# A change to a kernel

A Trainium2 kernel in raw Bass. Each change is traced through the code before it is run; then its result is given, and at the end why.

## The inputs

From the reference program:

~~~python
D_MODEL = 1024
BATCH = 1
SEQ = 512
DEPTH = 2
N_A_LAYERS = max(1, DEPTH // 2)
N_B_LAYERS = DEPTH - N_A_LAYERS
SSM_GROUP = 16
SSM_GROUPS = D_MODEL // SSM_GROUP
SSM_STATE = 64
STEP_MIN = 1e-3
STEP_MAX = 1e-1
N_HEADS = 16
QK_NOPE_DIM = 64
QK_ROPE_DIM = 32
QK_DIM = QK_NOPE_DIM + QK_ROPE_DIM
V_DIM = 64
Q_LORA_RANK = 384
KV_LORA_RANK = 256
ROPE_THETA = 10000.0
Q_BLOCK = 128
D_FF = -(-8 * D_MODEL // (3 * 256)) * 256
EPS = 1e-6
NEG_INF = -1e30
HEAD_DIM = 64
D_MIX = D_MODEL
HA = (D_MIX // 2) // (2 * HEAD_DIM)
HB = (D_MIX // 4) // HEAD_DIM
HC = (D_MIX // 4) // HEAD_DIM
WA = HA * 2 * HEAD_DIM
WB = HB * HEAD_DIM
WC = HC * HEAD_DIM
ROT_DIM = HEAD_DIM // 4
ROPE_THETA_2 = 500000.0
LN_EPS = 1e-5
SUBLN_EPS = 1e-5
DEEPNORM_ALPHA = (2 * DEPTH) ** 0.25
DEEPNORM_BETA = (8 * DEPTH) ** -0.25
SPLIT_SIZES = (WA, WA, WA, WA, WB, WB, WB, HB, WB, WC, WC, WC, WC)
VALUE_SEGMENTS = (2, 6, 11)
D_IN = sum(SPLIT_SIZES)
_drawn_inputs = setup_inputs
def setup_inputs(seed=0):
    out = dict(first_inputs(seed))
    for name, value in second_inputs(seed + 1).items():
        if name != "x":
            out[name + "_2"] = value
    return out
def setup_inputs(seed=0):
    import zlib
    import numpy as np
    out = dict(_drawn_inputs(seed))
    spreads = {}
    factors = {'mix_norm': 5.955,
     'ffn_norm': 2.876,
     'ssm_lambda_re': 8.0,
     'ssm_b_re': 3.227,
     'ssm_b_im': 3.226,
     'ssm_c_re': 3.194,
     'ssm_c_im': 3.221,
     'kv_in_norm': 8.0,
     'mla_kv_a_norm': 8.0,
     'mla_k_nope_norm': 8.0,
     'mla_k_rope_norm': 8.0,
     'mla_q_a_norm': 8.0,
     'mla_q_nope_norm': 8.0,
     'mla_q_rope_norm': 8.0,
     'ln_in_g_2': 2.726,
     'b_forget_2': 52.044,
     'lambda_q1_2': 2.934,
     'lambda_k1_2': 2.923,
     'lambda_q2_2': 8.0,
     'lambda_k2_2': 2.732,
     'subln_g_2': 8.0}
    for name, (base, spread) in spreads.items():
        noise = np.random.default_rng([zlib.crc32(name.encode()), seed]).standard_normal(out[name].shape)
        drawn = base * np.exp(spread * noise) if base else spread * noise
        out[name] = jnp.asarray(drawn.astype(out[name].dtype))
    for name, factor in factors.items():
        out[name] = (out[name] * factor).astype(out[name].dtype)
    return out
~~~

## The kernel

This version passes the check below. Parts that the changes do not touch are left out, as marked.

~~~python
import math
from contextlib import ExitStack
import numpy as np
import concourse.bass as bass
from concourse import mybir
F32 = mybir.dt.float32
F32R = mybir.dt.float32r
I32 = mybir.dt.int32
ACT = mybir.ActivationFunctionType
ALU = mybir.AluOpType
AX = mybir.AxisListType.X
P = 128
S = 512
D = 1024
KD = D // P
QT = S // P
# ... lines 17 to 23 left out
NH, DN, DR, DV = 16, 64, 32, 64
KQ, KKV = 3, 2
# ... lines 26 to 38 left out
for _n, _w in (("mix0", KD), ("mix1", KD), ("ffn0", KD), ("ffn1", KD), ("kvin", KD), ("ln_in_g", KD), ("ln_in_b", KD),
               ("ln_g0", KD), ("ln_g1", KD), ("ln_b0", KD), ("ln_b1", KD), ("q_a", KQ), ("kv_a", KKV), ("q_even", 1),
               ("q_odd", 1), ("k_head", 1), ("k_rope", 1), ("subln0", 1), ("subln1", 1), ("bf0", 1), ("bf1", 1), ("inv_freq", 1), ("phase", 1)):
# ... lines 42 to 46 left out
for _n, _w in (("ident", P), ("ones", P), ("rotate", P), ("from_here", P), ("minus8", P), ("causal", P),
               ("strict", P), ("strict_bias", P), ("lag0", GK), ("cosA", S), ("sinA", S),
               ("mean_even", P), ("mean_odd", P), ("mean_pair", P), ("fold", P)):
    CON[_n] = (_at, _at + _w)
    _at += _w
NCON = _at
# ... lines 53 to 61 stand in the diff
        self.eng, self.sem, self.base, self.k = eng, sem, 0, 0
    def __call__(self, ins):
        self.k += 1
        ins.then_inc(self.sem, 1)
        self.eng.wait_ge(self.sem, self.base + self.k)
# ... lines 67 to 82 left out
        self.name, self.base, self.turns, self.pattern = name, base, turns, pattern
        self.rows, self.first_tile = rows, first_tile
# ... lines 85 to 92 left out
        self.nc, self.base, self.size, self.at = nc, base, size, 0
# ... lines 94 to 101 left out
def build(nc, x_in, pos, vec, con, ssm_par, ssm_b, ssm_c, ssm_d, w_in, w_glu, w_gu0, w_dn0, w_a, w_q, w_k, w_v, w_o, w_gu1, w_dn1,
          w_p0, w_out0, w_p1, w_out1, w_bf, lam_in, out):
    stages = {}
# ... lines 105 to 115 left out
        st = Stage(name, at, turns, pattern, w, first)
        stages[name] = st
# ... lines 118 to 120 left out
    tiles = {}
    n = 0
    for st in order:
        tiles[st.name] = n
        if st.name != "b" and st.name[:-1] not in ("v", "mixed"):
            n += st.turns * st.n // (3 if st.name.startswith("dn") else 1)
    KB = 1024
# ... lines 128 to 134 left out
    wh = everywhere.tensor("wh", [P, 2, KD * P], F32R)
    wl = everywhere.tensor("wl", [P, 2, KD * P], F32R)
# ... lines 137 to 148 left out
    T = common.tensor("T", [P, 4, S])
# ... lines 150 to 154 left out
    rest = (rest[0] + 24 * KB, rest[1] - 24 * KB)
    def const(name):
        return cons[:, CON[name][0]:CON[name][1]]
    def mean_of(name):
        n = ("mean_even", "mean_odd", "mean_pair", "fold").index(name)
# ... lines 160 to 165 stand in the diff
        return vecs[:, VEC[name] + k:VEC[name] + k + 1]
    ffn_mem = Region(nc, *rest)
    hidH = ffn_mem.tensor("hidH", [P, KF, S], F32R)
    hidL = ffn_mem.tensor("hidL", [P, KF, S], F32R)
    s5 = Region(nc, *rest)
# ... lines 171 to 188 left out
    core = Region(nc, shared.base, 32 * KB)
# ... lines 190 to 206 left out
    Vm = Region(nc, shared.base, 16 * KB).tensor("Vm", [P, QT, D])
# ... lines 208 to 211 left out
    kvH = mla.tensor("kvH", [P, KD, S], F32R)
    kvL = mla.tensor("kvL", [P, KD, S], F32R)
# ... lines 214 to 217 left out
    ropeT = mla.tensor("ropeT", [P, S])
# ... lines 219 to 222 left out
    qtab = [mla.tensor(f"qtab{s}", [P, S]) for s in range(2)]
# ... lines 224 to 257 left out
    def head_of(n):
        half = slice((n % 2) * HEAD, (n % 2 + 1) * HEAD)
# ... lines 260 to 272 left out
    with ExitStack() as ctx:
        sems = {}
        def sem(name):
            if name not in sems:
                sems[name] = ctx.enter_context(nc.semaphore(name))
            return sems[name]
        banks = [ctx.enter_context(nc.psum_tensor(f"bank{n}", [P, S], F32)) for n in range(8)]
        w_loaded = [sem(f"w_loaded{n}") for n in range(4)]
        w_high, w_split, w_used, evicted = sem("w_high"), sem("w_split"), sem("w_used"), sem("evicted")
        high_ready, h_ready, sq_ready, x_ready = sem("high_ready"), sem("h_ready"), sem("sq_ready"), sem("x_ready")
# ... lines 283 to 285 left out
        def _(sp):
            def load(st, i, u):
                kts, k0 = st.pattern[u]
                slot = (st.base + u) % 4
                sp.wait_ge(w_split, st.block(i, u) + 1)
# ... lines 291 to 296 left out
                rows = bass.ds(row, P) if not isinstance(row, int) else slice(row, row + P)
# ... lines 298 to 452 left out
        def _(act):
            def ahead(st, i, u, last):
                v = u + 2
                if v >= st.n:
                    v -= st.n
                    if not last:
                        i = i + 1
                    elif st.name in following:
                        st, i = following[st.name], 0
                    else:
                        return
                split_high(st, i, v)
# ... lines 465 to 471 left out
            def output_high(pair):
                act.wait_ge(sem("pair_out"), pair + 1)
                nc.scalar.activation(kvH[:, pair, :], banks[6][:, :], ACT.Copy).then_inc(sem("ot_high"), 1)
# ... lines 475 to 485 left out
            def inverse_root(o, bank, scale, made, eps=0):
                step(nc.scalar.activation(o, bank, ACT.Ln, scale=scale, bias=tiny[0:o.shape[0], eps:eps + 1]))
                nc.scalar.activation(o, o, ACT.Exp, scale=-0.5).then_inc(made, 1)
# ... lines 489 to 491 left out
            nc.scalar.activation(sm[:, SM["step"], :], par[:, 2, :], ACT.Exp).then_inc(sem("step_ready"), 1)
# ... lines 493 to 510 left out
            def copy_w(q):
                for h in range(4):
# ... lines 513 to 515 left out
                    nc.scalar.activation(WM[:, h // 2, (h % 2) * 4:(h % 2) * 4 + 4, :].rearrange("p a b -> p (a b)"),
                                         banks[4 + h % 2][:, :], ACT.Copy).then_inc(sem("w_ready"), 1)
# ... lines 518 to 541 left out
            def turned_high(q):
                for t in range(2):
                    k = 2 * q + t
                    act.wait_ge(sem("z_turned"), k + 1)
                    nc.scalar.activation(zH[:, k, :], z_bank(t)[:, :], ACT.Copy).then_inc(sem("z_high"), 1)
# ... lines 547 to 562 left out
            for i in range(st.turns):
                for u in range(st.n):
                    ahead(st, i, u, i == st.turns - 1)
                    if u % 2:
                        pair = 2 * i + u // 2
                        act.wait_ge(w_used, st.block(i, u) + 3)
# ... lines 569 to 572 left out
            def feed_forward(layer, n):
                deviation(n, 1.0 / D, 0)
                st = stages[f"gu{layer}"]
                def gate_up(i, last):
                    for u in range(st.n):
                        ahead(st, i, u, last)
                        if u % 2:
                            pair = 2 * i + u // 2 + 22 * layer
                            act.wait_ge(sem("gate_ready"), pair + 1)
                            nc.scalar.activation(T[:, 1, :], T[:, 0, :], ACT.Silu).then_inc(sem("silu_ready"), 1)
                            act.wait_ge(sem("hid_ready"), pair + 1)
                            nc.scalar.activation(hidH[:, bass.ds(2 * i + u // 2, 1), :].rearrange("p o n -> p (o n)"),
                                                 T[:, 3, :], ACT.Copy).then_inc(sem("hid_high"), 1)
# ... lines 586 to 589 left out
            def probs(H, s, j):
                act.wait_ge(sem("max_ready"), 4 * H + j + 1)
                act.wait_ge(sem("transposed"), 4 * H + j + 1)
                n = (j + 1) * P
                nc.scalar.activation(Pb[s][:, POFF[j]:POFF[j] + n], banks[j % 2][:, 0:n], ACT.Exp, scale=-1.0,
                                     bias=nmax[:, s, j:j + 1], accum_out=den[:, s, j:j + 1]).then_inc(sem("probs_ready"), 1)
            def down(name, n=None, gain=None):
                st = stages[name]
                for i in range(st.turns):
                    for u in range(st.n):
                        ahead(st, i, u, i == st.turns - 1)
                        if u % 3 == 2:
                            prepare(n, 4 * i + u // 3, gain, xH)
            feed_forward(0, 1)
            down("dn0", 2, "mix1")
            act.wait_ge(w_used, stages["a"].base + 2)
            for k in range(KD):
                nc.scalar.activation(kvH[:, k, :], xT[:, k, :], ACT.Identity, scale=column("kvin", k)).then_inc(sem("kv_high"), 1)
            deviation(2, 1.0 / D, 0)
            def latent_root(n):
                o, scale = ((qst[0], 1.0 / (KQ * P)), (qst[1], 1.0 / (KKV * P)), (root, 1.0))[n]
                act.wait_ge(sem("latstat_ready"), n + 1)
                inverse_root(o[:, :], banks[5 + n][:, :], scale, sem("latroot_ready"))
            def latent_high(n):
                act.wait_ge(sem("latnorm_ready"), n + 1)
# ... lines 615 to 626 stand in the diff
                    act.wait_ge(sem("angle_ready"), 2)
                    nc.scalar.activation(ropeT[:, :], ropeT[:, :], ACT.Sin).then_inc(sem("rope_table"), 1)
                    act.wait_ge(sem("rope_table"), 1)
# ... lines 630 to 638 stand in the diff
                act.wait_ge(w_used, st.base + u + 3)
                nc.scalar.activation(T[:, 0, :], banks[2][:, :], ACT.Square).then_inc(sem("qsq_ready"), 1)
            def key_squares(pair):
                u = AT_B["k", pair]
                act.wait_ge(w_used, st.base + u + 3)
                nc.scalar.activation(T[:, 2, :], banks[3][:, :], ACT.Square).then_inc(sem("ksq_ready"), 1)
            def query_root(h):
                act.wait_ge(sem("qstat_ready"), h + 1)
                inverse_root(R[:, :], banks[7][:, :], 1.0, sem("rq_ready"))
            def key_root(pair):
                act.wait_ge(sem("kstat_ready"), pair + 1)
                inverse_root(acc[:, :], banks[7][:, :], 1.0, sem("rk_ready"))
# ... lines 651 to 657 stand in the diff
                if pair >= 2:
                    act.wait_ge(sem("pair_out"), pair - 1)
                nc.scalar.activation(turned_probs(pair, s)[:, 0:j + 1, j * P:(j + 1) * P],
                                     banks[4 + j % 2][:, 0:(j + 1) * P].rearrange("p (k q) -> p k q", q=P), ACT.Copy)\
                  .then_inc(sem("turned_act"), 1)
            ahead(st, 0, 0, True)
            query_squares(0)
            ahead(st, 0, 1, True)
            key_squares(0)
            store_values(0)
            store_values(1)
            query_root(0)
            store_values(2)
# ... lines 671 to 704 stand in the diff
            st = stages["w_o"]
            for j in range(KD):
                ahead(st, j // 4, j % 4, j >= 4)
                prepare(3, j, "ffn1", xH)
            feed_forward(1, 3)
            ahead_only("dn1")
            def layer_norm(m, last=False):
                nc.scalar.preload_act_table_set("natural_log_exp_and_others")
                act.wait_ge(sem("ln_mean_made"), m + 1)
                nc.scalar.activation(sd[:, :], banks[7][:, :], ACT.Copy, scale=1.0 / D).then_inc(sem("ln_mean"), 1)
# ... lines 715 to 722 left out
                for k in range(KD):
                    act.wait_ge(sem("ln_scaled"), 8 * m + k + 1)
                    if last:
                        nc.scalar.activation(xT[:, k, :], xT[:, k, :], ACT.Identity, bias=column(shift, k)).then_inc(sem("ln_h"), 1)
                    else:
                        nc.scalar.activation(xH[:, k, :], xT[:, k, :], ACT.Identity, bias=column(shift, k)).then_inc(sem("ln_high"), 1)
            def evict(st, i, u, to, func=ACT.Copy):
                ahead(st, i, u, i == st.turns - 1)
                act.wait_ge(w_used, st.block(i, u) + 3)
                return nc.scalar.activation(to, banks[(tiles[st.name] + u) % 4][:, :], func)
            layer_norm(0)
            for layer in range(2):
                st = stages[f"qk{layer}"]
                for n in range(8):
                    ahead(st, n // 4, n % 4, n >= 4)
                    act.wait_ge(w_used, st.base + n + 3)
                    slot = n if n < 4 else n + 4
                    nc.scalar.activation(qk[:, slot, :], banks[(tiles[st.name] + n) % 4][:, :], ACT.Copy, scale=q_scale(slot))\
                      .then_inc(evicted, 1)
# ... lines 742 to 748 left out
                for n in range(8):
                    ahead(st, n // 4, n % 4, n >= 4)
                    if n % 4 == 3:
                        half = n // 4
                        act.wait_ge(w_used, st.base + n + 3)
                        for j in range(2):
                            nc.scalar.activation(Vall[:, j, half * S:(half + 1) * S], value_bank(layer, half, j), ACT.Copy)\
                              .then_inc(sem(f"v_stored{half}"), 1)
# ... lines 757 to 767 left out
                def evict_mixed(u):
                    ahead(mixed, u // 4, u % 4, u >= 12)
                    kind, slot = MIXED[u]
                    to = gates[:, slot, :] if kind == "gate" else qk[:, slot, :]
                    act.wait_ge(w_used, mixed.base + u + 3)
                    nc.scalar.activation(to, banks[2 + u % 2 if u < 12 else 7][:, :], ACT.Copy,
                                         scale=q_scale(slot) if kind == "qk" else 1.0).then_inc(sem("mixed_evicted"), 1)
                def copy_pair(h, j):
                    act.wait_ge(sem("shares_turned"), 32 * layer + 4 * h + j + 1)
                    act.wait_ge(sem("weighed"), 20 * layer + h)
                    nc.scalar.activation(PT[:, 0:j + 1, j * P:(j + 1) * P], banks[4 + j % 2][:, 0:(j + 1) * P].rearrange("p (k q) -> p k q", q=P),
                                         ACT.Copy).then_inc(sem("turned_copied"), 1)
# ... lines 780 to 801 left out
                def gated_high(f):
                    act.wait_ge(sem("gated"), 8 * layer + f + 1)
                    nc.scalar.activation(gH[:, f, :], T[:, f % 4, :], ACT.Copy).then_inc(sem("gated_high"), 1)
# ... lines 805 to 832 left out
                for h in range(4):
                    H = 4 * layer + h
# ... lines 835 to 866 left out
        def _(dve):
            step = Steps(dve, sem("dve_steps"))
            def ahead(st, i, u, last):
                v = u + 2
                if v >= st.n:
                    v -= st.n
                    if not last:
                        i = i + 1
                    elif st.name in following:
                        st, i = following[st.name], 0
                    else:
                        return
                split_low(st, i, v)
# ... lines 880 to 1062 left out
            def turned_low(q):
                for t in range(2):
                    k = 2 * q + t
                    dve.wait_ge(sem("z_high"), k + 1)
                    nc.vector.tensor_tensor(zL[:, k, :], z_bank(t)[:, :], zH[:, k, :].bitcast(F32), ALU.subtract).then_inc(h_ready, 1)
# ... lines 1068 to 1103 left out
            for i in range(st.turns):
                for u in range(st.n):
                    ahead(st, i, u, i == st.turns - 1)
                    if u % 2:
# ... lines 1108 to 1110 left out
                        dve.sem_inc(evicted, 2)
# ... lines 1112 to 1115 left out
            def feed_forward(layer, n):
                inverse(n)
                st = stages[f"gu{layer}"]
                def gate_up(i, last):
                    for u in range(st.n):
                        ahead(st, i, u, last)
                        dve.wait_ge(w_used, st.block(i, u) + 3)
                        pair = 2 * i + u // 2 + 22 * layer
                        if u % 2 == 0:
                            step(nc.vector.tensor_tensor(T[:, 0, :], bank(st, u), R[:, :], ALU.mult))
                            dve.sem_inc(evicted, 1)
# ... lines 1127 to 1129 left out
                        dve.sem_inc(evicted, 1)
# ... lines 1131 to 1141 left out
            for i in range(st.turns):
                for u in range(st.n):
                    ahead(st, i, u, i == st.turns - 1)
                    if u % 3 == 2:
                        j = 4 * i + u // 3
                        dve.wait_ge(w_used, st.block(i, u) + 3)
                        if j >= 4:
                            dve.wait_ge(x_ready, 8 * 1 + j - 3)
                        nc.vector.tensor_tensor(T[:, j % 4, :], bank(st, u // 3), xT[:, j, :], ALU.add).then_inc(sem("x_perm"), 1)
                        dve.wait_ge(sem("x_perm"), j + 1)
                        dve.sem_inc(evicted, 1)
                        prepare(2, j, "mix1", xH, xL)
            dve.sem_inc(sem("hid_used0"), 1)
            def row_least(h, j):
                s = h % 2
                dve.wait_ge(sem("scores_ready"), 4 * h + j + 1)
                nc.vector.tensor_reduce(nmax[:, s, j:j + 1], banks[j % 2][:, 0:(j + 1) * P], AX, ALU.min).then_inc(sem("max_ready"), 1)
# ... lines 1159 to 1172 left out
            for k in range(KD):
                dve.wait_ge(sem("kv_high"), k + 1)
                nc.vector.scalar_tensor_tensor(kvL[:, k, :], xT[:, k, :], column("kvin", k), kvH[:, k, :].bitcast(F32),
                                               ALU.mult, ALU.subtract).then_inc(sem("kv_low"), 1)
            inverse(2)
            def normalise(tiles_of):
                for n in tiles_of:
                    dve.wait_ge(sem("latroot_ready"), 1 if n < KQ else 2 if n < 5 else 3)
                    gain = column("q_a", n) if n < KQ else column("kv_a", n - KQ) if n < 5 else column("k_rope")
                    scale = qst[0] if n < KQ else qst[1] if n < 5 else root
                    nc.vector.scalar_tensor_tensor(latent(n), latent(n), gain, scale[:, :], ALU.mult, ALU.mult)\
                      .then_inc(sem("latnorm_ready"), 1)
                    dve.wait_ge(sem("latnorm_ready"), n + 1)
                for n in tiles_of:
                    if n < 5:
                        hi, lo = (cqH[:, n, :], cqL[:, n, :]) if n < KQ else (cvH[:, n - KQ, :], cvL[:, n - KQ, :])
                        dve.wait_ge(sem("lat_high"), n + 1)
# ... lines 1190 to 1198 stand in the diff
                dve.sem_inc(evicted, 1)
                if n == 2:
                    dve.wait_ge(sem("pos_loaded"), 16)
# ... lines 1202 to 1224 stand in the diff
                step(nc.vector.tensor_tensor(qst[s][:, :], banks[2][:, :], R[:, :], ALU.mult))
                dve.sem_inc(sem("q_used"), 1)
                nc.vector.tensor_tensor(qst[s][:, :], qst[s][:, :], qtab[s][:, :], ALU.mult).then_inc(sem("qk_ready"), 1)
            def head_keys(pair):
                dve.wait_ge(sem("rk_ready"), pair + 1)
                for s, rows in enumerate((top, bottom)):
                    step(nc.vector.scalar_tensor_tensor(kst[pair % 2][s][rows, :], banks[3][rows, :], vecs[rows, VEC["k_head"]:VEC["k_head"] + 1],
                                                        acc[rows, :], ALU.mult, ALU.mult))
                dve.sem_inc(sem("kv_used"), 1)
# ... lines 1234 to 1244 stand in the diff
            for h in range(NH):
                pair, s = h // 2, h % 2
# ... lines 1247 to 1254 stand in the diff
                    row_least(h + 1, 0)
# ... lines 1256 to 1271 stand in the diff
            def add_to_x(name, after):
                st = stages[name]
                blocks = 3 if name.startswith("dn") else 1
                for j in range(KD):
                    for b in range(blocks):
                        ahead(st, j // 4, j % 4 * blocks + b, j >= 4)
                    dve.wait_ge(w_used, st.block(j // 4, j % 4 * blocks + blocks - 1) + 3)
                    step(nc.vector.tensor_tensor(xT[:, j, :], bank(st, j % 4), xT[:, j, :], ALU.add))
                    dve.sem_inc(evicted, 1)
# ... lines 1281 to 1289 left out
            output_low(NH // 2 - 1)
# ... lines 1291 to 1301 left out
            def layer_norm(m, last=False):
                gain, shift = (("ln_in_g", "ln_g0", "ln_g1")[m], ("ln_in_b", "ln_b0", "ln_b1")[m])
                def low(k):
                    dve.wait_ge(sem("ln_high"), 8 * m + k + 1)
                    nc.vector.scalar_tensor_tensor(xL[:, k, :], xT[:, k, :], column(shift, k), xH[:, k, :].bitcast(F32),
                                                   ALU.add, ALU.subtract).then_inc(h_ready, 1)
# ... lines 1308 to 1319 left out
                dve.wait_ge(h_ready, 56 + 16 * m)
                for k in range(KD):
                    nc.vector.tensor_scalar(xT[:, k, :], xT[:, k, :], column(shift, k), None, ALU.add).then_inc(sem("ln_h"), 1)
                dve.wait_ge(sem("ln_h"), 8 * m + 8)
            layer_norm(0)
            for layer in range(2):
# ... lines 1326 to 1361 left out
                for n in range(8):
# ... lines 1363 to 1367 left out
                    if n % 4 == 3:
                        half = n // 4
                        dve.wait_ge(w_used, st.base + n + 3)
                        for j in range(2, 4):
                            nc.vector.tensor_copy(Vall[:, j, half * S:(half + 1) * S], value_bank(layer, half, j))\
                              .then_inc(sem(f"v_stored{half}"), 1)
                mixed = stages[f"mixed{layer}"]
                def row_least(n, j):
                    dve.wait_ge(sem("scores_made"), 4 * (UNITS * layer + n) + j + 1)
                    nc.vector.tensor_reduce(least[:, n % 3, j:j + 1], banks[j % 2][:, 0:(j + 1) * P], AX, ALU.min)\
                      .then_inc(sem("least_ready"), 1)
# ... lines 1379 to 1388 left out
                def normalise_pair(h):
                    dve.wait_ge(sem("pair_root"), 4 * layer + h + 1)
                    nc.vector.scalar_tensor_tensor(T[:, h, :], banks[6][:, :], sub_gain, R[:, :], ALU.mult, ALU.mult).then_inc(sem("o_taken"), 1)
                def gate_pair(h):
                    dve.wait_ge(sem("silu_gates"), 3 * layer + 1)
                    dve.wait_ge(sem("o_taken"), 8 * layer + h + 1)
                    nc.vector.tensor_tensor(T[:, h, :], T[:, h, :], gates[:, h, :], ALU.mult).then_inc(sem("gated"), 1)
# ... lines 1396 to 1448 left out
                for h in range(4):
                    H = 4 * layer + h
# ... lines 1451 to 1483 left out
        def _(pe):
            def product(st, i, u, hi, lo, bank, first=True, last=True, tile_ready=None):
                s, (kts, k0) = (st.base + u) % 2, st.pattern[u]
                pe.wait_ge(w_split, st.block(i, u) + 5)
                for kt in range(kts):
                    k = kt + (k0 if st.name.startswith("dn") else 0)
                    if tile_ready:
                        pe.wait_ge(h_ready, tile_ready + kt)
                    w = slice(kt * P, (kt + 1) * P)
                    nc.tensor.matmul(bank, wh[:, s, w], hi[:, k, :], start=first and kt == 0, stop=False)
                    nc.tensor.matmul(bank, wh[:, s, w], lo[:, k, :], start=False, stop=False)
                    ins = nc.tensor.matmul(bank, wl[:, s, w], hi[:, k, :], start=False, stop=last and kt == kts - 1)
                ins.then_inc(w_used, 1)
            def project(name, hi, lo, tile_ready=None, after_first=None):
                st = stages[name]
                def turn(i, first=False):
                    for u in range(st.n):
                        pe.wait_ge(evicted, tiles[name] + st.n * i + u + 1)
                        product(st, i, u, hi, lo, banks[(tiles[name] + u) % 4][:, :],
                                tile_ready=tile_ready if first and u == 0 else None)
                        if first and u == 0:
                            after_first()
                if tile_ready:
                    turn(0, first=True)
                    repeat(pe, st.turns - 1, lambda i, last: turn(i + 1))
                else:
                    repeat(pe, st.turns, lambda i, last: turn(i))
# ... lines 1511 to 1535 left out
            def states(q):
# ... lines 1537 to 1540 left out
                else:
                    pe.wait_ge(evicted, tiles["w_glu"] + 4)
                for g in range(QG):
                    half, pair = halves(g % 2), g // 2
# ... lines 1545 to 1548 left out
            def outputs(q):
                def y(pair, h):
                    return z_bank(pair // 4)[halves(h), pair % 4 * P:(pair % 4 + 1) * P]
                if q:
                    pe.wait_ge(h_ready, KD + 2 * q)
# ... lines 1554 to 1576 left out
            def glu_part(u, ks):
                st = stages["w_glu"]
                pe.wait_ge(w_split, st.block(0, u) + 5)
                bank, s = banks[(tiles["w_glu"] + u) % 4][:, :], (st.base + u) % 2
                for k in ks:
                    w = slice(k * P, (k + 1) * P)
                    pe.wait_ge(h_ready, KD + k + 1)
# ... lines 1584 to 1586 left out
                if ks[-1] == KD - 1:
                    ins.then_inc(w_used, 1)
            st = stages["w_in"]
            for n in range(KD):
                i, u = n // 4, n % 4
                pe.wait_ge(evicted, n + 1)
# ... lines 1593 to 1601 left out
                pe.wait_ge(w_split, st.block(0, 0) + 5)
                for k in range(KD):
                    w = slice(k * P, (k + 1) * P)
                    pe.wait_ge(h_ready, k + 1)
# ... lines 1606 to 1608 left out
                    if k == KD - 1:
                        ins.then_inc(w_used, 1)
# ... lines 1611 to 1632 left out
            for u in range(2, st.n):
                pe.wait_ge(evicted, tiles["w_glu"] + u + 1)
                product(st, 0, u, zH, zL, banks[(tiles["w_glu"] + u) % 4][:, :])
            def glu_turn(i, last):
                for u in range(st.n):
                    pe.wait_ge(evicted, tiles["w_glu"] + st.n * (i + 1) + u + 1)
                    product(st, i + 1, u, zH, zL, banks[(tiles["w_glu"] + u) % 4][:, :])
            repeat(pe, st.turns - 1, glu_turn)
            def feed_forward(layer, n, h):
                project(f"gu{layer}", xH, xL, h, lambda: statistic(n))
                name = f"dn{layer}"
                st = stages[name]
                def turn(i, last):
                    for u in range(st.n):
                        kts, k0 = st.pattern[u]
                        pe.wait_ge(sem("hid_split"), KF * layer + k0 + kts)
                        tile = tiles[name] + u // 3
                        if u % 3 == 0:
                            pe.wait_ge(evicted, tiles[name] + 4 * i + u // 3 + 1)
                        product(st, i, u, hidH, hidL, banks[tile % 4][:, :], first=u % 3 == 0, last=u % 3 == 2)
                repeat(pe, st.turns, turn)
            feed_forward(0, 1, 17)
            def scores(h, j):
                pair, s = h // 2, h % 2
                if j == 0:
# ... lines 1658 to 1663 stand in the diff
                nc.tensor.matmul(o[:, j * P:n], minus_unit[:, :], causal[:, :], start=False, stop=True).then_inc(sem("scores_ready"), 1)
            def turn_probs(h, j):
                s = h % 2
                pe.wait_ge(sem("probs_shared"), 4 * h + j + 1)
                if h == 0 and j < 2:
                    pe.wait_ge(sem("v_got"), 8)
# ... lines 1670 to 1677 left out
            def weigh(pair, ks):
                if ks[0] == 0:
                    pe.wait_ge(sem("turned_act"), 6 * pair + 6)
                    pe.wait_ge(sem("turned_dve"), 2 * pair + 2)
                    if pair:
                        pe.wait_ge(h_ready, 32 + pair)
                for k in ks:
                    for s in range(2):
                        h = 2 * pair + s
                        ins = nc.tensor.matmul(banks[6][s * DV:(s + 1) * DV, k * P:S], Vm[:, k, h * DV:(h + 1) * DV],
                                               turned_probs(pair, s)[:, k, k * P:S], start=k == 0, stop=k == QT - 1)
                if ks[-1] == QT - 1:
                    ins.then_inc(sem("pair_out"), 1)
            def latent_mean(n):
                group = ((0, 1, 2), (3, 4), (5,))[n]
                pe.wait_ge(sem("latsq_ready"), group[-1] + 1)
                if n == 2:
                    pe.wait_ge(sd_ready, 3)
                    pe.wait_ge(sem("means_loaded"), 16)
                for m in group:
                    ins = nc.tensor.matmul(banks[5 + n][:, :], mean_of("mean_even") if n == 2 else const("ones"), latent_square(m),
                                           start=m == group[0], stop=m == group[-1])
                ins.then_inc(sem("latstat_ready"), 1)
            st = stages["a"]
            for u in range(6):
                if u == KQ:
                    pe.wait_ge(sem("kv_low"), KD)
                pe.wait_ge(evicted, tiles["a"] + u + 1)
                hi, lo = (xH, xL) if u < KQ else (kvH, kvL)
                product(st, 0, u, hi, lo, banks[(tiles["a"] + u) % 4][:, :], tile_ready=25 if u == 0 else None)
                if u == 0:
                    statistic(2)
# ... lines 1710 to 1716 stand in the diff
                pe.wait_ge(sem("q_used"), h + 1)
                product(st, 0, AT_B["q", h], cqH, cqL, banks[2][:, :])
            def pair_keys(pair):
                pe.wait_ge(sem("kv_used"), pair + 1)
                product(st, 0, AT_B["k", pair], cvH, cvL, banks[3][:, :])
            def query_mean(h):
# ... lines 1723 to 1736 stand in the diff
                half, j = m // 4, m % 4
# ... lines 1738 to 1746 stand in the diff
                    nc.tensor.matmul(o, cvH[:, kt, rows], wl[:, b % 2, w], start=False, stop=False)
                    ins = nc.tensor.matmul(o, cvL[:, kt, rows], wh[:, b % 2, w], start=False, stop=kt == KKV - 1)
                ins.then_inc(sem("v_made"), 1)
# ... lines 1750 to 1800 stand in the diff
                pe.wait_ge(sem("ln_sum"), m + 1)
                nc.tensor.matmul(banks[7][:, :], const("ones"), acc[:, :], start=True, stop=True).then_inc(sem("ln_mean_made"), 1)
                pe.wait_ge(sem("ln_mean"), m + 1)
                for k in range(KD):
# ... lines 1805 to 1808 left out
            for layer in range(2):
# ... lines 1810 to 1815 left out
                def rotate(n):
                    pe.wait_ge(evicted, tiles[f"qk{layer}"] + n + 5)
# ... lines 1818 to 1821 left out
                for n in range(8):
                    pe.wait_ge(evicted, tiles[st.name] + n + 1)
# ... lines 1824 to 1829 left out
                for n in range(8):
                    half, s = n // 4, (st.base + n) % 2
                    pe.wait_ge(w_split, st.base + n + 5)
                    for kt in range(2):
                        k = n % 4 * 2 + kt
                        w = slice(kt * S, (kt + 1) * S)
                        for j in range(QT):
                            if k == 0 and half == 0:
                                pe.wait_ge(evicted, tiles[f"out{layer}"] + j + 1)
# ... lines 1839 to 1842 left out
                            rows = slice(j * P, (j + 1) * P)
# ... lines 1844 to 1846 left out
                    ins.then_inc(w_used, 1)
# ... lines 1848 to 1850 left out
                def head_scores(n, j):
# ... lines 1852 to 1858 left out
                    if n >= 8:
                        rows = slice(32 * (n - 8), 32 * (n - 8) + 4)
                        nc.tensor.matmul(o[:, 0:w], cq_exact[rows, j * P:w], ck_exact[rows, 0:w], start=False, stop=False)
                    nc.tensor.matmul(o[:, j * P:w], minus_unit[:, :], causal[:, :], start=False, stop=True).then_inc(sem("scores_made"), 1)
                def quarter(u, q):
                    bank = banks[2 + u % 2 if u < 12 else 7][:, :]
                    s = (mixed.base + u) % 2
                    if q == 0:
                        pe.wait_ge(w_split, mixed.base + u + 5)
# ... lines 1868 to 1878 left out
                    if q == 3:
                        ins.then_inc(w_used, 1)
# ... lines 1881 to 1955 left out
                def stick_scores(h):
                    H = 4 * layer + h
                    half = slice((h % 2) * HEAD, (h % 2 + 1) * HEAD)
# ... lines 1959 to 1967 left out
                def stick_sums(h):
                    H = 4 * layer + h
# ... lines 1970 to 1978 left out
                def stick_out(h):
                    H = 4 * layer + h
# ... lines 1981 to 2022 left out
def _constants():
# ... lines 2024 to 2036 left out
    head, dim, half = j // 64, j % 64, 8
# ... lines 2038 to 2129 left out
~~~

## The check

Each version is built for the chip and then run in the instruction-level simulator with its race detector on. The run must end, and the outputs must be finite and agree with the reference within bounds. A version can fail by a data race, a semaphore race, a deadlock, NaN or inf, wrong values, a read of memory that it has not written, or a refusal by the build. The simulator fills memory that was never written with NaN and refuses most reads of bytes that still belong to an earlier tile. The race detector takes semaphore waits and drains, with what follows from them, as order. Queue order serves between TensorE's matmuls and transposes, except in the row-tile case below; on another engine it does not order a compute instruction's write after an earlier compute instruction's read, whatever the distance. It also counts as data races, when nothing orders them, two engines on one PSUM bank and 32-partition quadrant, reads included; two matmuls from different row tiles of one tiling mode into one bank and quadrant; and two Pool instructions in which different Q7 cores both read or both write the same 16 partitions, the cores being counted from each operand's start partition. A wait on an engine's compute instruction covers its earlier compute instructions. Most reads of SBUF or PSUM bytes last written under another tensor's name are refused, padding included.

## Change 1, to the kernel above

~~~diff
--- before.py
+++ after.py
@@ -53,9 +53,9 @@
 SM = {n: k for k, n in enumerate(
     "step lrs decay sarg carg sin cos lis t den rden am fr fi r2 r4 r8 p2r p2i p4r p4i tpool u0r u0i u1r u1i".split())}
 HEAD = 64
-BLOCKS_B = [("q", 0), ("k", 0), ("v", 0), ("v", 1), ("q", 1)]
+BLOCKS_B = [("q", 0), ("k", 0), ("v", 0), ("v", 1), ("q", 1), ("k", 1)]
 for _p in range(1, NH // 2):
-    BLOCKS_B += [("q", 2 * _p), ("k", _p), ("q", 2 * _p + 1)]
+    BLOCKS_B += [("q", 2 * _p), ("q", 2 * _p + 1)] + [("k", _p + 1)] * (_p + 1 < NH // 2)
 AT_B = {kind: n for n, kind in enumerate(BLOCKS_B)}
 class Steps:
     def __init__(self, eng, sem):
@@ -160,6 +160,8 @@
         return means[:, n * P:(n + 1) * P]
     def turned_probs(pair, s):
         return (PTa, PTc)[pair % 2][:, s, :, :]
+    def value_parts(m):
+        return banks[(4, 5, 0, 1, 4, 5, 4, 5)[m]][:, :]
     def latent_square(n):
         return T[:, n, :] if n < 4 else sq[:, n - 4, :]
     def column(name, k=0):
@@ -615,12 +617,12 @@
                 nc.scalar.activation(cqH[:, n, :] if n < KQ else cvH[:, n - KQ, :], latent(n), ACT.Copy).then_inc(sem("lat_high"), 1)
             st = stages["a"]
             for n in range(6):
-                ahead(st, 0, n, True)
                 if n == KQ + 1:
                     latent_root(0)
                 if n == KQ + 2:
                     for m in range(KQ):
                         latent_high(m)
+                ahead(st, 0, n, True)
                 act.wait_ge(sem("lat_ready"), n + 1)
                 nc.scalar.activation(latent_square(n), latent(n), ACT.Square).then_inc(sem("latsq_ready"), 1)
                 if n == KQ:
@@ -630,9 +632,9 @@
                     nc.scalar.activation(qtab[1][0:DN, :], ropeT[DN:P, :], ACT.Copy).then_inc(sem("rope_table"), 1)
                     nc.scalar.preload_act_table_set("natural_log_exp_and_others")
             latent_root(1)
-            latent_root(2)
             latent_high(KQ)
             latent_high(KQ + 1)
+            latent_root(2)
             st = stages["b"]
             def query_squares(h):
                 u = AT_B["q", h]
@@ -651,7 +653,7 @@
             def store_values(m):
                 half, j = m // 4, m % 4
                 act.wait_ge(sem("v_made"), m + 1)
-                nc.scalar.activation(Vm[:, j, half * S:(half + 1) * S], banks[4 + m % 2][:, :], ACT.Copy).then_inc(sem("v_got"), 1)
+                nc.scalar.activation(Vm[:, j, half * S:(half + 1) * S], value_parts(m), ACT.Copy).then_inc(sem("v_got"), 1)
             def copy_turned(h, j):
                 pair, s = h // 2, h % 2
                 act.wait_ge(sem("transposed"), 4 * h + j + 9)
@@ -671,34 +673,39 @@
             key_root(0)
             store_values(3)
             ahead(st, 0, 2, True)
-            for j in range(QT):
+            for j in range(2):
                 store_values(4 + j)
                 probs(0, 0, j)
+            store_values(6)
+            store_values(7)
             ahead(st, 0, 3, True)
+            query_squares(1)
+            probs(0, 0, 2)
             ahead(st, 0, 4, True)
-            query_squares(1)
+            key_squares(1)
             query_root(1)
+            probs(0, 0, 3)
+            ahead(st, 0, 5, True)
+            key_root(1)
             for h in range(NH):
                 pair, s = h // 2, h % 2
                 if h + 2 < NH:
+                    query_squares(h + 2)
                     ahead(st, 0, AT_B["q", h + 2], True)
-                    query_squares(h + 2)
                 for j in range(QT):
                     if j < 3:
                         copy_turned(h, j)
                     if h + 1 < NH:
                         probs(h + 1, 1 - s, j)
                     if j == 1 and h + 2 < NH:
-                        if s == 0:
-                            ahead(st, 0, AT_B["k", pair + 1], True)
-                            key_squares(pair + 1)
                         query_root(h + 2)
-                    if j == 2 and s == 0 and pair + 1 < NH // 2:
-                        key_root(pair + 1)
-                if pair and s and pair < NH // 2 - 1:
+                        if s and pair + 2 < NH // 2:
+                            key_squares(pair + 2)
+                            ahead(st, 0, AT_B["k", pair + 2], True)
+                    if j == 2 and s and pair + 2 < NH // 2:
+                        key_root(pair + 2)
+                if pair and s == 0:
                     output_high(pair - 1)
-                if h == NH - 2:
-                    output_high(NH // 2 - 2)
             output_high(NH // 2 - 1)
             act.wait_ge(sem("lam_sums"), 1)
             nc.scalar.activation(tiny[:, 8:12], banks[7][:, 0:4], ACT.Exp).then_inc(sem("lam_exp"), 1)
@@ -1190,9 +1197,9 @@
                         nc.vector.tensor_tensor(lo, latent(n), hi.bitcast(F32), ALU.subtract).then_inc(sem("lat_split"), 1)
             st = stages["a"]
             for n in range(6):
-                ahead(st, 0, n, True)
                 if n == KQ + 2:
                     normalise(range(KQ))
+                ahead(st, 0, n, True)
                 dve.wait_ge(w_used, st.block(0, n) + 3)
                 nc.vector.tensor_tensor(latent(n), bank(st, n), R[:, :], ALU.mult).then_inc(sem("lat_ready"), 1)
                 dve.wait_ge(sem("lat_ready"), n + 1)
@@ -1202,23 +1209,24 @@
                     step(nc.vector.tensor_copy(kst[0][0][:, :], posI[:, :]))
                     step(nc.vector.tensor_scalar(kst[0][0][:, :], kst[0][0][:, :], column("inv_freq"), None, ALU.mult))
                     reduced(ropeT[:, :], kst[0][0][:, :], column("phase"), kst[0][1][:, :]).then_inc(sem("angle_ready"), 1)
-                if n == KQ + 1:
-                    dve.wait_ge(sem("rope_table"), 2)
-                    step(nc.vector.memset(ropeT[0:DN, :], 1.0))
-                    step(nc.vector.memset(qtab[1][DN:P, :], 1.0))
-                    for to, table, gain in ((qtab[0], ropeT, "q_even"), (qtab[1], qtab[1], "q_odd")):
-                        step(nc.vector.tensor_scalar(to[:, :], table[:, :], column(gain), -1.0 / math.sqrt(DN + DR), ALU.mult, ALU.mult))
-            normalise(range(KQ, 6))
+            normalise(range(KQ, 5))
+            normalise(range(5, 6))
             st = stages["b"]
             top, bottom = slice(0, DN), slice(DN, P)
             scale = 1.0 / math.sqrt(DN + DR)
             nc.vector.tensor_tensor(T[:, 3, :], latent(5), ropeT[:, :], ALU.mult).then_inc(sem("krope_part"), 1)
             ahead(st, 0, 0, True)
             ahead(st, 0, 1, True)
+            dve.wait_ge(sem("rope_table"), 2)
+            step(nc.vector.memset(ropeT[0:DN, :], 1.0))
+            step(nc.vector.memset(qtab[1][DN:P, :], 1.0))
+            for to, table, gain in ((qtab[0], ropeT, "q_even"), (qtab[1], qtab[1], "q_odd")):
+                step(nc.vector.tensor_scalar(to[:, :], table[:, :], column(gain), -scale, ALU.mult, ALU.mult))
             dve.wait_ge(sem("krope_folded"), 1)
-            for p in range(2):
+            def rope_rows(p):
                 step(nc.vector.tensor_copy(kst[p][0][bottom, :], banks[6][bottom, :]))
                 step(nc.vector.tensor_copy(kst[p][1][top, :], banks[6][top, :]))
+            rope_rows(0)
             def head_queries(h):
                 s = h % 2
                 dve.wait_ge(sem("rq_ready"), h + 1)
@@ -1234,11 +1242,16 @@
             head_queries(0)
             head_keys(0)
             ahead(st, 0, 2, True)
-            for j in range(QT):
-                row_least(0, j)
+            row_least(0, 0)
+            row_least(0, 1)
+            rope_rows(1)
             ahead(st, 0, 3, True)
+            row_least(0, 2)
             ahead(st, 0, 4, True)
             head_queries(1)
+            row_least(0, 3)
+            ahead(st, 0, 5, True)
+            head_keys(1)
             def output_low(pair):
                 dve.wait_ge(sem("ot_high"), pair + 1)
                 nc.vector.tensor_tensor(kvL[:, pair, :], banks[6][:, :], kvH[:, pair, :].bitcast(F32), ALU.subtract).then_inc(h_ready, 1)
@@ -1247,8 +1260,6 @@
                 take_sums(h, slice(0, 3))
                 for j in range(3):
                     share_probs(h, j)
-                if pair >= 2 and s == 0:
-                    output_low(pair - 2)
                 if h + 2 < NH:
                     ahead(st, 0, AT_B["q", h + 2], True)
                 if h + 1 < NH:
@@ -1256,16 +1267,16 @@
                     row_least(h + 1, 1)
                 take_sums(h, slice(3, 4))
                 share_probs(h, 3)
-                if h == NH - 1:
-                    output_low(NH // 2 - 2)
+                if pair and s:
+                    output_low(pair - 1)
+                if s == 0 and 1 <= pair < NH // 2 - 1:
+                    head_keys(pair + 1)
                 if h + 2 < NH:
-                    if s == 0:
-                        ahead(st, 0, AT_B["k", pair + 1], True)
                     head_queries(h + 2)
+                if s and pair + 2 < NH // 2:
+                    ahead(st, 0, AT_B["k", pair + 2], True)
                 if h + 1 < NH:
                     row_least(h + 1, 2)
-                if s == 0 and pair + 1 < NH // 2:
-                    head_keys(pair + 1)
                 copy_turned(h)
                 if h + 1 < NH:
                     row_least(h + 1, 3)
@@ -1658,6 +1669,8 @@
                     pe.wait_ge(sem("qk_ready"), h + 1)
                     pe.wait_ge(sem("kv_used"), pair + 2)
                 pe.wait_ge(sem("probs_ready"), 4 * h + j + 1)
+                if h == 0 and j < 2:
+                    pe.wait_ge(sem("v_got"), 3 + j)
                 n = (j + 1) * P
                 o = banks[j % 2]
                 nc.tensor.matmul(o[:, 0:n], qst[s][:, j * P:n], kst[pair % 2][s][:, 0:n], start=True, stop=False)
@@ -1710,7 +1723,6 @@
                 if u == KQ:
                     latent_mean(0)
             latent_mean(1)
-            latent_mean(2)
             pe.wait_ge(evicted, tiles["b"] + 4)
             st = stages["b"]
             def head_queries(h):
@@ -1723,14 +1735,14 @@
                 pe.wait_ge(sem("qsq_ready"), h + 1)
                 if h:
                     pe.wait_ge(sem("rq_ready"), h)
-                    pe.wait_ge(sem("rk_ready"), (h + 1) // 2)
+                    pe.wait_ge(sem("rk_ready"), min(h // 2 + 1, NH // 2))
                 else:
                     pe.wait_ge(sem("latroot_ready"), 3)
                 nc.tensor.matmul(banks[7][:, :], mean_of("mean_odd" if h % 2 else "mean_even"), T[:, 0, :], start=True, stop=True)\
                   .then_inc(sem("qstat_ready"), 1)
             def key_mean(pair):
                 pe.wait_ge(sem("ksq_ready"), pair + 1)
-                pe.wait_ge(sem("rq_ready"), 2 * pair + 1)
+                pe.wait_ge(sem("rq_ready"), max(2 * pair, 1))
                 nc.tensor.matmul(banks[7][:, :], mean_of("mean_pair"), T[:, 2, :], start=True, stop=True)\
                   .then_inc(sem("kstat_ready"), 1)
             def values(m):
@@ -1738,9 +1750,9 @@
                 b = st.base + AT_B["v", half]
                 if j == 0:
                     pe.wait_ge(w_split, b + 5)
-                if m >= 2:
-                    pe.wait_ge(sem("v_got"), m - 1)
-                o, rows = banks[4 + m % 2][:, :], slice(j * P, (j + 1) * P)
+                if m >= 4:
+                    pe.wait_ge(sem("v_got"), (1, 2, 5, 6)[m - 4])
+                o, rows = value_parts(m), slice(j * P, (j + 1) * P)
                 for kt in range(KKV):
                     w = slice(kt * S, (kt + 1) * S)
                     nc.tensor.matmul(o, cvH[:, kt, rows], wh[:, b % 2, w], start=kt == 0, stop=False)
@@ -1750,51 +1762,77 @@
                 if j == QT - 1:
                     pe.wait_ge(sem("v_made"), m + 1)
                     pe.sem_inc(w_used, 1)
+            st_o = stages["w_o"]
+            def output_part(u, ks):
+                b = st_o.base + u
+                if ks[0] == 0:
+                    pe.wait_ge(sem("q_used"), NH + 1)
+                    pe.wait_ge(sem("kv_used"), NH // 2 + 1)
+                    pe.wait_ge(w_split, b + 5)
+                o = banks[(tiles["w_o"] + u) % 4][:, :]
+                for k in ks:
+                    w = slice(k * P, (k + 1) * P)
+                    pe.wait_ge(h_ready, 33 + k)
+                    nc.tensor.matmul(o, wh[:, b % 2, w], kvH[:, k, :], start=k == 0, stop=False)
+                    nc.tensor.matmul(o, wh[:, b % 2, w], kvL[:, k, :], start=False, stop=False)
+                    ins = nc.tensor.matmul(o, wl[:, b % 2, w], kvH[:, k, :], start=False, stop=k == KD - 1)
+                if ks[-1] == KD - 1:
+                    ins.then_inc(w_used, 1)
             pe.wait_ge(sem("lat_split"), KQ)
             head_queries(0)
+            latent_mean(2)
             pe.wait_ge(sem("lat_split"), KQ + KKV)
             pair_keys(0)
-            pe.wait_ge(sem("krope_part"), 1)
-            pe.wait_ge(sem("latroot_ready"), 2)
-            nc.tensor.matmul(banks[6][:, :], mean_of("fold"), T[:, 3, :], start=True, stop=True).then_inc(sem("krope_folded"), 1)
             values(0)
             query_mean(0)
             values(1)
             key_mean(0)
+            pe.wait_ge(sem("krope_part"), 1)
+            pe.wait_ge(sem("latroot_ready"), 2)
+            nc.tensor.matmul(banks[6][:, :], mean_of("fold"), T[:, 3, :], start=True, stop=True).then_inc(sem("krope_folded"), 1)
             values(2)
             values(3)
-            for j in range(QT):
-                values(4 + j)
-                scores(0, j)
+            values(4)
+            values(5)
+            scores(0, 0)
+            values(6)
+            scores(0, 1)
+            values(7)
             head_queries(1)
+            scores(0, 2)
+            pair_keys(1)
             query_mean(1)
+            scores(0, 3)
+            key_mean(1)
             for h in range(NH):
                 pair, s = h // 2, h % 2
                 if h + 2 < NH:
                     head_queries(h + 2)
-                if h == NH - 2:
-                    weigh(pair - 1, range(QT))
-                between = s and 1 <= pair < NH // 2 - 1
                 for j in range(QT):
                     turn_probs(h, j)
                     if h + 1 < NH:
                         scores(h + 1, j)
-                    if j == 1:
-                        if s == 0 and pair + 1 < NH // 2:
-                            pair_keys(pair + 1)
-                        if between:
-                            weigh(pair - 1, range(2))
-                        if h + 2 < NH:
-                            query_mean(h + 2)
-                    if j == 2:
-                        if s == 0 and pair + 1 < NH // 2:
-                            key_mean(pair + 1)
-                        if between:
-                            weigh(pair - 1, range(2, QT))
+                    if j == 1 and h + 2 < NH:
+                        query_mean(h + 2)
+                    if pair and s == 0 and j in (1, 2):
+                        weigh(pair - 1, range(2 * j - 2, 2 * j))
+                    if s and pair + 2 < NH // 2:
+                        if j == 1:
+                            pair_keys(pair + 2)
+                        if j == 2:
+                            key_mean(pair + 2)
+                    if h == NH - 2 and j:
+                        output_part(0, range(2 * j - 2, 2 * j))
+                    if h == NH - 1 and j % 2:
+                        output_part(1, range(j - 1, j + 1))
             weigh(NH // 2 - 1, range(QT))
+            output_part(0, range(6, KD))
+            output_part(1, range(4, KD))
             pe.wait_ge(sem("lam_products"), 1)
             nc.tensor.matmul(banks[7][:, 0:4], const("ones")[0:HEAD, :], tiny[0:HEAD, 4:8], start=True, stop=True).then_inc(sem("lam_sums"), 1)
-            project("w_o", kvH, kvL, 33, lambda: None)
+            for u in range(2, KD):
+                pe.wait_ge(evicted, tiles["w_o"] + u + 1)
+                product(st_o, u // 4, u % 4, kvH, kvL, banks[(tiles["w_o"] + u) % 4][:, :])
             pe.wait_ge(sem("lam_exp"), 1)
             feed_forward(1, 3, 41)
             def layer_norm(m):
~~~

### Trace

1. Hunks in order.
 - BLOCKS_B is reordered: k1 moves to block 5, and k(p+1) follows q(2p+1).
 - `value_parts` gives PSUM banks (4,5,0,1,4,5,4,5).
 - ACT stage a: `ahead` moves after root(0) and the highs; `latent_root(2)` moves after `latent_high(4)`.
 - ACT `store_values` and the attention loop are reordered.
 - DVE stage a: `ahead` moves; the `ropeT` memset and `qtab` building move from n == 4 to after `krope_part`; `normalise` is split.
 - DVE: `rope_rows(1)`, `head_keys` and `output_low` are moved.
 - PE: `scores` gains a `v_got` wait; `latent_mean(2)` and the fold are later; the rk/rq waits change; `output_part` runs w_o blocks 0 and 1 early in banks chosen by `tiles["w_o"]`.

2. Block order. New list: q0=0, k0=1, v0=2, v1=3, q1=4, k1=5, q2=6, q3=7, k2=8, q4=9, ... k7=23, q14=24, q15=25: 26 blocks, as before (5+21). PE consumes 0, 1, values (2, 3), `head_queries(1)`=4, `pair_keys(1)`=5, then h=0: 6; h=1: 7 and 8; h=2: 9; h=13: 25. ACT and DVE call `ahead` 0..5, then h=0: 6; h=1: 7, 8; h=13: 25. All three agree, and `ahead` 24 and 25 carry the split on to w_o blocks 0 and 1, if `following` maps b to w_o (left out).

3. Value banks. `values(4)` in bank 4 waits `v_got` 1, `values(5)` waits 2, `values(6)` waits 5 (store 4), `values(7)` waits 6 (store 5). `scores(0,0)` on bank 0 waits 3 and `scores(0,1)` waits 4, matching stores 2 and 3. Does `values(6)` lock with ACT? Store 4 comes before `probs(0,0)`, so it arrives. Store 5 comes after `probs(0,0)`, which needs `scores(0,0)`, issued before `values(6)`. Closed.

4. Start of b. ACT root(2) needs `latent_mean(2)`, which now sits behind PE `head_queries(0)`. That product needs `lat_split` 3 and block b0's split, from `ahead(a,4)`; both precede. `normalise(range(KQ, 5))` needs `latroot_ready` 2 only, and ACT gives highs 3 and 4 before root(2). `normalise(range(5, 6))` waits 3. `query_mean(0)` on bank 7 waits 3. No cycle.

5. Means in bank 7. The order is query_mean(1), key_mean(1), query_mean(2), query_mean(3), key_mean(2), query_mean(4). The waits: query_mean(2) needs rk 2; query_mean(3) needs rq 3, rk 2; key_mean(2) needs rq 4; query_mean(4) needs rk 3. Each names the previous reader of the bank. `key_mean(1)` needs rq 2, given by `query_root(1)`, which ACT issues before `key_root(1)`. Closed.

6. `krope_part` and the moved memset. The new DVE order is:
`nc.vector.tensor_tensor(T[:, 3, :], latent(5), ropeT[:, :], ALU.mult).then_inc(sem("krope_part"), 1)`; `ahead(st, 0, 0, True)`; `ahead(st, 0, 1, True)`; `dve.wait_ge(sem("rope_table"), 2)`; `step(nc.vector.memset(ropeT[0:DN, :], 1.0))`.
First, is the Sin write ordered before the read? DVE waited `latroot_ready` 3, an ACT instruction issued after Sin, so yes.
Second, the top rows: previously 1.0 at this product, now the Sin values. That matters only if `latent(5)` and fold use rows 0..63; those lines are left out, so it stays open.

7. Is the memset ordered after the product's read of `ropeT[0:64]`? Both are on DVE, and queue order does not order a write after an earlier read there. The Trainium skill's Vector page says the DRAIN between ops is not a data fence and a held wait is what orders. `Steps.__call__` waits after its own instruction, so the memset's `step` comes too late. `rope_table` 2 was reached by ACT in stage a, well before this product. The wait for `krope_folded`, which would cover the read through PE's `pe.wait_ge(sem("krope_part"), 1)`, stands after the memset and the two qtab writes.

8. Can the two `ahead` calls supply the order? They split blocks b2 and b3, after ACT's high parts. ACT's `ahead(0,0)` and `ahead(0,1)` stand around `query_squares(0)`, which needs w_used for block 0. Reusing the two-slot `wh` for b2 and b3 needs blocks 0 and 1 used. PE finishes both (`head_queries(0)`, `pair_keys(0)`) on `lat_split` 5 and `latent_mean(2)`, all before `krope_part`. The fold now stands after `values(0)`, `query_mean(0)`, `values(1)` and `key_mean(0)`, so it feeds none of this. PE's `values(0)` does wait on b2's split, which covers the product, but nothing PE signals from there is awaited by DVE before the memset: block 2's `w_used` increment comes only at `values(3)`. The body of `split_low` is left out; only a wait that covers the product, or an explicit drain, inside it would close this. Its printed users treat it as pipelined, with `w_split` awaited by PE and SP. On the printed lines the read and the write are unordered.

9. Before the change the memset ran at n == 4, before the product, with `step` after it, so this pair is new.

10. `rope_rows(1)`. It reads bank 6 after `row_least(0,1)`. Its steps precede `kv_used` from `head_keys(1)`, and PE needs `kv_used` 3 at `scores(2,0)`, before `weigh(0)` writes bank 6 at h=2. `kst[1]` is complete by then as well. Closed.

11. `weigh` and outputs. `weigh(pair-1)` runs at h=2·pair, j=1 and 2; `output_high` at the end of that h; `output_low` at h=2·pair+1, giving `h_ready` 33+(pair-1). `weigh(pair)` waits 32+pair. `copy_turned` for pair ≥ 2 waits `pair_out` ≥ pair-1, given two heads before. Closed.

12. `output_part`. Tiles before a: 8+16+44+8 = 76 (turn counts partly inferred), plus 6 = 82, so w_o 0 uses bank 2 and w_o 1 bank 3. The waits `q_used` 17 and `kv_used` 9 cover the last DVE readers at h=13 and h=12. At h=14, j=3, k=5 needs `h_ready` 38, from `output_low(5)` at h=13. Part 1 at h=15 needs k up to 3. The tails for k=6 and 7 follow `weigh(7)`. `w_used` rises for block 0 and then block 1. Blocks 2 and 3 use banks 0 and 1, whose last readers are covered by `probs_shared` for head 15. Closed.

13. Weighing. The schedule of blocks, banks and roots holds together and no cycle appears. The fault met first is DVE's memset of `ropeT[0:DN]`, unordered after `krope_part`'s read of the same rows; it is static, so a detector should name it on any schedule. The top-row value change is a lesser, open doubt. The forecast is a data race, with the unseen `split_low` as the only thing that could close it.

Verdict before the run: it fails with a data race (chance of passing: 17 in 100).

### Result

The version failed with a data race.

~~~text
RaceCondition: Single-core race (core 0)
WRITE(ropeT_111) without proper synchronization with prior op READ(ropeT_111) which is DVE instruction #462, but this WRITE is only synchronized with DVE instructions through #461.
Prior Instruction I-4892 : DVE TensorTensor wait:S[latnorm_ready]>=6 out=[dt.float32@T_62_set+1536:[[2048, 128], [1, 512]]] in=[dt.float32@Oall_96_set+2560:[[4096, 128], [1, 512]], dt.float32@ropeT_111_set:[[512, 128], [1, 512]]] op=AluOpType.mult  update:S[krope_part]++1
Current Instruction I-4898 : DVE Memset wait:S[rope_table]>=2 out=[dt.float32@ropeT_111_set:[[512, 64], [1, 512]]] mode=Const constant=1065353216  update:S[dve_steps]++1
~~~

## Trying a fix

Step 7 found this fault. The READ, DVE #462 (I-4892), is the product signalling `krope_part`; the WRITE, I-4898, is `memset(ropeT[0:DN, :], 1.0)`, ordered only through #461. Its `rope_table` 2 wait does not cover #462. A repair must await `krope_part` 1 before that memset.

~~~diff
--- before.py
+++ after.py
@@ -1218,4 +1218,5 @@
             ahead(st, 0, 0, True)
             ahead(st, 0, 1, True)
+            dve.wait_ge(sem("krope_part"), 1)
             dve.wait_ge(sem("rope_table"), 2)
             step(nc.vector.memset(ropeT[0:DN, :], 1.0))
~~~

The wait for `krope_part` 1 completes the product's read before the memset, and the following steps keep the later table writes in order. The awaited increment is DVE's own earlier one, so no cycle or count changes. The remaining risk is values: the product now sees Sin results in rows 0 to 63 instead of ones, harmless only if the left-out fold or projection nulls them, which is likely. A later hidden race in the reordered attention is the lesser risk. Chance of passing: 76 in 100.

The patched version passed the check.

The run confirms the cause: with the wait on `krope_part` the race is gone and no second fault shows; the patched version was not run on a chip. The patch cures the fault and keeps the whole change, giving up only the chance of the memset starting before the product completes. The forecast's "likely" on the top rows was a guess at left-out lines; the pass bears it out for the checked inputs. The try's "must await `krope_part` 1" is too strong: any wait ahead of the memset that covers the read would order the pair, for example moving the `krope_folded` wait up. No other printed place needs mending.

## Why change 1 failed

The deciding rule comes from the check's text: off TensorE, queue order does not order a compute instruction's write after an earlier compute instruction's read. Before the change the memset ran at `n == KQ + 1`, ahead of the product and with a `step` wait, so no later write of these rows had to be held back for the product's read.

On a chip this is likely harmless: the Trainium skill calls the Vector queue strict FIFO, the splits stand between, and its measured hazard is a read after a write. It gives no guarantee for this pair; not run.

The trace in hindsight. Steps 7 and 8 decided it, and the run bears them out.

Step 7, "the two qtab writes": three qtab writes precede the `krope_folded` wait, one memset and two `tensor_scalar`. Step 7, "a held wait is what orders": the Vector page also lists one intervening op as removing its measured read-after-write case, and its measured case is not a write after a read.

Step 8, "all before `krope_part`": false for `pair_keys(0)`, which follows `latent_mean(2)` on PE and is not awaited before the product.

Step 12, "The tails for k=6 and 7": part 1's tail is k=4 to 7.

The message settles step 8's doubt about the left-out `split_low`. The patched version keeps the product before the memset and its outputs agree within bounds, so step 6's doubt about the top rows is settled for these inputs. Step 12's tile numbers rest partly on inferred turn counts.

To carry over. When an overwrite of a buffer is moved from before to after a read of it on the same engine, and that engine is not TensorE, check for a wait ahead of the overwrite that covers the read, or an explicit drain of that engine between the two. The wait may be on the read's own increment, on the increment of a later compute instruction of that engine, or on another engine's increment that itself follows such a wait. A wait placed after the overwrite, or an older count from another engine, does not serve.
